# A change to a kernel

A Trainium2 kernel in raw Bass. Each change is traced through the code before it is run; then its result is given, and at the end why.

## The inputs

From the reference program:

~~~python
D_MODEL = 1024
BATCH = 1
SEQ = 256
DEPTH = 1
LRU_WIDTH = 1024
LRU_BLOCKS = 16
LRU_BLOCK_W = LRU_WIDTH // LRU_BLOCKS
CONV_WIDTH = 4
LRU_C = 8.0
HEAD_DIM = 64
N_Q_HEADS = 16
N_KV_HEADS = 4
Q_PER_KV = N_Q_HEADS // N_KV_HEADS
ATTN_WIDTH = N_Q_HEADS * HEAD_DIM
KV_WIDTH = N_KV_HEADS * HEAD_DIM
WINDOW = 128
BLOCK = 128
ROPE_THETA = 10000.0
D_FF = 2816
MACARON_SCALE = 0.5
NORM_EPS = 1e-6
MASK_VALUE = -1e30
IN_WIDTH = 2 * LRU_WIDTH + ATTN_WIDTH + 2 * KV_WIDTH + 2 * D_MODEL
IN_SPLITS = (
    LRU_WIDTH,
    2 * LRU_WIDTH,
    2 * LRU_WIDTH + ATTN_WIDTH,
    2 * LRU_WIDTH + ATTN_WIDTH + KV_WIDTH,
    2 * LRU_WIDTH + ATTN_WIDTH + 2 * KV_WIDTH,
    2 * LRU_WIDTH + ATTN_WIDTH + 2 * KV_WIDTH + D_MODEL,
)
DEPTH_2 = 2
CONV_WIDTH_2 = 512
CONV_GROUPS = 8
CONV_K = 3
MLA_HEADS = 8
MLA_Q_LORA = 256
MLA_KV_LORA = 128
MLA_NOPE = 64
MLA_ROPE = 32
MLA_V = 64
MLA_QK = MLA_NOPE + MLA_ROPE
DIL_PATTERNS = ((128, 1), (512, 4), (2048, 16))
DIL_HEADS = 8
def setup_inputs(seed=0):
    out = dict(first_inputs(seed))
    for name, value in second_inputs(seed + 1).items():
        if name != "x":
            out[name + "_2"] = value
    return out
def setup_inputs(seed=0):
    import zlib
    import numpy as np
    out = dict(_drawn_inputs(seed))
    spreads = {}
    factors = {'lru_b_a': 8.0,
     'lru_b_x': 8.0,
     'attn_sinks': 2.697,
     'ffn2_post_g': 3.133,
     'norm_g_2': 4.304,
     'b_gate_2': 4.319,
     'conv_b_2': 25.754,
     'q_a_norm_g_2': 8.0,
     'kv_a_norm_g_2': 8.0,
     'mla_q_norm_g_2': 8.0,
     'mla_k_norm_g_2': 8.0,
     'dil_q_norm_g_2': 30.447,
     'dil_k_norm_g_2': 30.14}
    for name, (base, spread) in spreads.items():
        noise = np.random.default_rng([zlib.crc32(name.encode()), seed]).standard_normal(out[name].shape)
        drawn = base * np.exp(spread * noise) if base else spread * noise
        out[name] = jnp.asarray(drawn.astype(out[name].dtype))
    for name, factor in factors.items():
        out[name] = (out[name] * factor).astype(out[name].dtype)
    return out
~~~

## The kernel

This version passes the check below. Parts that the changes do not touch are left out, as marked.

~~~python
import math
from contextlib import ExitStack
import concourse.bass as bass
import numpy as np
from concourse import mybir
F32 = mybir.dt.float32
F32R = mybir.dt.float32r
U16 = mybir.dt.uint16
ALU = mybir.AluOpType
ACT = mybir.ActivationFunctionType
AX = mybir.AxisListType
P = 128
SEQ = 256
TOK = SEQ // P
D = 1024
# ... lines 16 to 19 left out
LAYERS = 2
# ... lines 21 to 29 left out
HEAD = 64
# ... lines 31 to 35 left out
MLA_HEADS = 8
NOPE = 64
ROPE2 = 32
QK = NOPE + ROPE2
DIL_HEADS = 8
DIL_GROUPS = 3
# ... lines 42 to 49 left out
FFN_TILES = 6 * FF_STEPS
# ... lines 51 to 55 left out
LAYER_AT = FFN2_AT + FFN_TILES
LAYER_CHUNKS = 22
LAYER_TILES = 4 * LAYER_CHUNKS + 3 + 12 + 8
# ... lines 59 to 70 left out
        at, after = layer_at(layer), layer_at(layer + 1)
# ... lines 72 to 80 left out
        at, s = min(free)
# ... lines 82 to 90 left out
        before = taken.setdefault(p, [])
# ... lines 92 to 109 left out
L_NORM, L_CONVW, L_CONVB, L_QA, L_KVA, L_DQ, L_DK, L_GQ = 0, 8, 20, 24, 26, 27, 30, 33
L_GK = L_GQ + ROPE2
L_GCOL = L_GK + ROPE2
N_LP = L_GCOL + 2
GATE_CHUNKS = 6
def At(base, layer=0, per=0):
    return base + layer * per
class Steps:
    def __init__(self, eng, sem):
        self.eng, self.sem, self.n = eng, sem, 0
    def mark(self, ins):
        ins.then_inc(self.sem, 1)
        self.n += 1
# ... lines 123 to 140 left out
DIL_UNITS = [(0, even_odd(list(range(h, h + 4)))) for h in range(0, DIL_HEADS, 4)] + [
    (1, [h, h + 1]) for h in range(0, DIL_HEADS, 2)]
STRIDE = 2
SUB = P // STRIDE
UNITS1 = [(qt, even_odd(heads)) for qt, heads in units_two_tiles(Q_HEADS)]
UNITS1_BY_DVE = 3
UNITS_MLA = units_two_tiles(MLA_HEADS)
UNITS_LAYER = len(UNITS_MLA) + len(DIL_UNITS)
def block_program(nc, x, x_feat, weights, consts, params1, gains, lru_w, layer_params, gate_bias, out):
    ctx = ExitStack()
    with ctx:
        def sb(name, shape, dt=F32, align=32):
            return ctx.enter_context(nc.sbuf_tensor(name, shape, dt, align_bytes=align))
        def sem(name):
            return ctx.enter_context(nc.semaphore(name))
# ... lines 156 to 162 left out
        y2_hi = sb("y2_hi", [P, KD, SEQ], F32R, ROW)
        y2_lo = sb("y2_lo", [P, KD, SEQ], F32R, ROW)
        res = sb("res", [P, TOK, D])
        norm = sb("norm", [P, TOK, D])
# ... lines 167 to 175 left out
        probs = sb("probs", [P, 1024])
        probs_t = sb("probs_t", [P, 1024])
        planes = sb("planes", [P, 2048], U16)
        swapped = sb("swapped", [P, 2048], U16)
# ... lines 180 to 225 left out
        lp = view(0, N_LP)
        dil_v = view(256, DIL_GROUPS, TOK, 512)
        dil_q = view(3328, 4 * DIL_GROUPS, SEQ)
        dil_k = view(6400, 4 * DIL_GROUPS, SEQ)
# ... lines 230 to 278 left out
        def turned_count(f, i, toks):
            return 4 * f + (1 if i == 0 else i - FF_STEPS + 4) + (toks[0] if len(toks) == 1 else 0)
        def swap_before(f, i):
# ... lines 282 to 291 stand in the diff
            return v.rearrange("p (h n) -> p h n", h=2)
        def hidden_count(f, i, toks):
            return (FF_STEPS + 1) * f + i + 1 + (toks[0] if len(toks) == 1 else 0)
        def pair(fill):
            return psum[:, 2 * (fill % 2):2 * (fill % 2) + 2, :]
        def strided(v):
            return v.rearrange("p (a r) -> p r a", r=STRIDE)
        def grouped(v):
            return v.rearrange("p (r a) -> p r a", r=STRIDE)
        def second_half(fill):
            return pair(fill).rearrange("p b n -> p (b n)")
        def wide(b, n):
            return psum[:, b:8, :].rearrange("p b n -> p (b n)")[:, 0:n]
# ... lines 305 to 313 left out
        hi_ready = sem("hi_ready")
# ... lines 315 to 349 left out
        act_freed = sem("act_freed")
# ... lines 351 to 354 left out
        probs_normed = sem("probs_normed")
        sums_inverted = sem("sums_inverted")
        probs_scaled = sem("probs_scaled")
# ... lines 358 to 366 stand in the diff
        abs_exp = sem("abs_exp")
        rope_ready = sem("rope_ready")
        qk_turned = sem("qk_turned")
# ... lines 370 to 399 left out
        lora_turned = sem("lora_turned")
        lora_hi = sem("lora_hi")
        lora_lo = sem("lora_lo")
        dil_squares = sem("dil_squares")
# ... lines 404 to 410 stand in the diff
        mla_sums = sem("mla_sums")
        mla_rstd = sem("mla_rstd")
        mla_ready = sem("mla_ready")
# ... lines 414 to 431 left out
        def fill_of(chunk):
            return chunk if chunk < 3 else chunk + 2
# ... lines 434 to 437 left out
        def _(sp):
            for t in range(ALL_TILES):
                if t < KD // 2:
                    sp.dma_start(first_pair(t), x_feat[t, :, :]).then_inc(feat_loaded[t], 16)
                if t in SWAPS:
# ... lines 443 to 452 stand in the diff
                if t == 3:
                    for tok in range(TOK):
                        sp.dma_start(res[:, tok, :], x[tok * P:(tok + 1) * P, :]).then_inc(x_loaded[tok], 16)
            done = TOK * (2 + LAYERS)
            sp.wait_ge(x_ready, done + 1)
            sp.dma_start(out[0:P, :], res[:, 0, :]).then_inc(x_stored, 16)
            for h in range(2):
                part = slice(512 * h, 512 * (h + 1))
                sp.wait_ge(x_ready, done + 2 + h)
                sp.dma_start(out[P:2 * P, part], res[:, 1, part]).then_inc(x_stored, 16)
            sp.wait_ge(x_stored, 16 * 3)
# ... lines 464 to 510 left out
        def _(act):
            step = Steps(act, act_step)
            next_tile = 0
            def split_hi(t):
# ... lines 515 to 517 left out
                act.activation(slot(t)[0], raw_place(t), ACT.Copy).then_inc(hi_ready, 1)
# ... lines 519 to 552 left out
            def bank_copies(dst, f0, src, scale, done):
                for b in range(2):
                    act.activation(dst[:, f0 + 2 * b:f0 + 2 * b + 2, :].rearrange("p f s -> p (f s)"),
                                   src[:, 512 * b:512 * (b + 1)], ACT.Copy, scale=scale).then_inc(done, 1)
            def load_gain(n):
                act.dma_start(gain_row, gains[n, :, :]).then_inc(gain_loaded, 16)
            def load_layer(l):
                act.dma_start(lp, layer_params[l, :, :]).then_inc(layer_loaded, 16)
            def swish(f, i, tok, base):
# ... lines 562 to 570 left out
                act.activation(ff_t[:, tok, :], psum[:, gate_bank(i, tok), 0:FF_STEP], ACT.Tanh,
                               scale=ff_scale[:, tok:tok + 1]).then_inc(swish_tanh, 1)
            def hidden_pack(f, i):
                act.wait_ge(hidden_ready, TOK * (FF_STEPS * f + i) + TOK)
                ff = (ff_a, ff_b)[i % 2].rearrange("p a b c -> p (a b c)").bitcast(U16)
                act.activation(ff_planes.rearrange("p (h n) -> p h n", h=2), ff.rearrange("p (n h) -> p h n", h=2),
                               ACT.Copy).then_inc(hidden_packed, 1)
            def hidden_join(f, i):
                act.wait_ge(hidden_swapped, 16 * packed_count(f, i))
                act.wait_ge(hidden_lo, hidden_count(f, i - 1, (0, 1)))
                act.activation(ff_joined.rearrange("p a b -> p (a b)").bitcast(U16).rearrange("p (n h) -> p h n", h=2),
                               ff_swapped.rearrange("p (h n) -> p h n", h=2), ACT.Copy).then_inc(hidden_joined, 1)
            def joined_copy(f, i):
# ... lines 584 to 587 left out
                act.activation(y1_hi[:, h:h + 2, :], ff_joined, ACT.Copy).then_inc(hidden_hi, 1)
            def hidden_copy(f, i, toks):
# ... lines 590 to 592 left out
                act.activation(y1_hi[:, h:h + 2, cols], psum[:, 2, :].rearrange("p (a s) -> p a s", s=SEQ)[:, :, cols],
                               ACT.Copy).then_inc(hidden_hi, 1)
            def block1_scales():
# ... lines 596 to 598 left out
                act.activation(soft[:, 1, :], soft[:, 0, :], ACT.Exp, scale=-1.0).then_inc(abs_exp, 1)
# ... lines 600 to 692 left out
            def probs_copy(u):
# ... lines 694 to 696 left out
                act.activation(probs_t[:, 0:512], psum[:, 4, :], ACT.Copy).then_inc(probs_act, 1)
# ... lines 698 to 715 left out
            act.activation(kv_tok, pair(F_KV), ACT.Copy).then_inc(act_freed, 1)
# ... lines 717 to 725 left out
            def heads_copy(e):
                v, part = head_bank(e)
                act.wait_ge(values_ready, (1, 2, 4, 6)[e])
                act.activation(y2_hi[part], v, ACT.Copy).then_inc(heads_hi, 1)
# ... lines 730 to 734 left out
            def tanh_part(half, which):
                act.wait_ge(ri_ready, 2 * half + which + 1)
                fill = (F_R0, F_I0, F_R1, F_I1)[2 * half + which]
                dst = lru_i if which else lru_a
# ... lines 739 to 742 left out
                ins.then_inc(act_freed, 1)
# ... lines 744 to 754 left out
            for c in range(2, MIX_CHUNKS - 2):
                t = At(MIX_AT + 4 * c)
                u = c - 6
                if c == 5:
                    act.wait_ge(qk_turned, 1)
                    act.activation(q_t[:, 0:4, :].rearrange("p a s -> p (a s)"), wide(4, 1024), ACT.Copy,
                                   scale=HEAD ** -0.5).then_inc(q_copied, 1)
                if 0 <= u - 1 < len(UNITS1):
                    probs_copy(At(u))
                if c == 7:
                    chunk_done(t)
                    act.activation(gelu[:, 4:8, :], pair(F_GATE1).rearrange("p b (f s) -> p (b f) s", s=SEQ), ACT.Copy
                                   ).then_inc(act_freed, 1)
# ... lines 768 to 771 left out
                if c in (2, 3):
                    h = c - 2
                    act.activation(q_tok[:, :, h * 512:(h + 1) * 512], pair(F_Q0 + h), ACT.Copy).then_inc(act_freed, 1)
                if c in (4, 5):
                    h = c - 4
                    act.activation(xb[:, 4 * h:4 * h + 4, CONV1 - 1:XB_W],
                                   pair(F_XB0 + h).rearrange("p b (f s) -> p (b f) s", s=SEQ), ACT.Copy
                                   ).then_inc(act_freed, 1)
                    act.wait_ge(edge_cleared, 1)
                    act.wait_ge(*freed(F_XB0 + h))
                    for f in range(4 * h, 4 * h + 4):
                        ins = act.activation(xc[:, f, :], xb[:, f, 0:SEQ], ACT.Identity,
                                             scale=par[:, B_CONVW + f:B_CONVW + f + 1],
                                             bias=par[:, B_CONVB + f:B_CONVB + f + 1])
                    ins.then_inc(conv_begun, 1)
                if c == 6:
                    act.activation(gelu[:, 0:4, :], pair(F_GATE0).rearrange("p b (f s) -> p (b f) s", s=SEQ), ACT.Copy
                                   ).then_inc(act_freed, 1)
# ... lines 790 to 794 left out
                if 8 <= c <= 11:
                    j = c - 8
                    act.activation(gate_t[:, j // 2, :, (j % 2) * 512:(j % 2 + 1) * 512],
                                   pair((F_GL0, F_GL1, F_GA0, F_GA1)[j]), ACT.Tanh, scale=0.5).then_inc(act_freed, 1)
                if c == 5:
                    act.wait_ge(qk_turned, 2)
                    act.activation(k_t.rearrange("p a s -> p (a s)"), psum[:, 4, :], ACT.Copy).then_inc(k_copied, 1)
                if c == 8:
# ... lines 803 to 806 left out
                    act.activation(lru_e.rearrange("p f s -> p (f s)"), lru_e.rearrange("p f s -> p (f s)"),
                                   ACT.Tanh, scale=GELU_C * GELU_A).then_inc(gelu_tanh, 1)
                if c == 9:
                    act.wait_ge(decay_ready, 2)
                    act.wait_ge(gelu_ready, 2)
                    act.activation(lru_e.rearrange("p f s -> p (f s)"), lru_a.rearrange("p f s -> p (f s)"),
                                   ACT.Square).then_inc(decay_squared, 1)
# ... lines 814 to 832 left out
                if c == 9:
                    act.wait_ge(sqrt_arg, 1)
                    flat = lru_e.rearrange("p f s -> p (f s)")
                    act.activation(flat, flat, ACT.Sqrt, scale=0.25).then_inc(sqrt_done, 1)
# ... lines 837 to 861 left out
            for l in range(LAYERS):
                base = At(LAYER_AT, l, LAYER_TILES)
# ... lines 864 to 869 left out
                rows_mla = [[(j * P * (qt + 1), (j + 1) * P * (qt + 1), qt * MLA_HEADS + h)
                             for j, h in enumerate(heads)] for qt, heads in UNITS_MLA]
                rows_dil = [[(j * SEQ * (qt + 1), (j + 1) * SEQ * (qt + 1), qt * DIL_HEADS + min(heads) + j)
# ... lines 873 to 915 stand in the diff
                        chunk_done(t)
                        up = psum[:, 4:8, :].rearrange("p b (h n) -> p (b h) n", n=P)
                        act.activation(qk[:, :, MLA_HEADS:, 0:NOPE],
                                       up[:, :, 0:NOPE].rearrange("p (t h) n -> p t h n", t=TOK), ACT.Copy
                                       ).then_inc(up_copied, 1)
                        act.activation(mla_v.rearrange("p t (h n) -> p (t h) n", n=HEAD), up[:, :, NOPE:P],
                                       ACT.Copy).then_inc(up_copied, 1)
                    if c != 3 and c < LAYER_CHUNKS + 1:
                        chunk_done(t)
                    if c == 1:
                        z = norm[:, 0, :].rearrange("p (t n) -> p t n", t=TOK)
                        for n, (lo, hi) in enumerate(((0, 256), (256, 384))):
# ... lines 928 to 932 left out
                        act.activation(z[:, :, 0:416], pair(0)[:, :, 0:416], ACT.Copy).then_inc(act_freed, 1)
# ... lines 934 to 941 left out
                    if c == 8:
                        act.activation(dil_v[:, 0, :, :], pair(fill_of(c - 1)), ACT.Copy).then_inc(act_freed, 1)
                    if c in (9, 10):
# ... lines 945 to 947 left out
                        act.activation(dil_v[(high, low)[c - 9], 2, :, :], filled[high], ACT.Copy
                                       ).then_inc(act_freed, 1)
                    if c in (11, 12):
                        z = norm[:, c - 11, :].rearrange("p (t n) -> p t n", t=TOK)
                        act.activation(z, pair(fill_of(c - 1)), ACT.Tanh, scale=0.5).then_inc(silu_tanh, 1)
                    if c == 13:
                        act.wait_ge(scores_ready, At(UB + 3, l, UNITS_LAYER))
                        act.activation(a_c, pair(fill_of(c - 1)).rearrange("p b (f s) -> p (b f) s", s=SEQ), ACT.Copy
                                       ).then_inc(act_freed, 1)
                    if c == 16:
                        act.activation(a_z, pair(fill_of(c - 1)).rearrange("p b (f s) -> p (b f) s", s=SEQ), ACT.Tanh,
                                       scale=0.5).then_inc(silu_tanh, 1)
# ... lines 960 to 962 left out
                    if 17 <= c <= 22:
                        i = c - 17
                        pre = ga_t[:, i // 2, :, (i % 2) * 512:(i % 2 + 1) * 512]
# ... lines 966 to 973 stand in the diff
                            gain = lp[:, L_QA + k:L_QA + k + 1]
                            act.activation(y2_hi[:, 4 + k, :], wide(4, 1024)[:, k * SEQ:(k + 1) * SEQ], ACT.Copy,
                                           scale=gain).then_inc(lora_hi, 1)
                    if c == 4:
                        act.activation(qk_sq, qk, ACT.Square).then_inc(mla_squares, 1)
                    if 0 <= u < UNITS_LAYER:
                        exps(At(UB + u + 1, l, UNITS_LAYER), rows2[u])
                    refill(t + 2)
                    if c == 8:
                        for r in range(2):
                            act.wait_ge(mla_turned, At(r + 1, l, 4))
                            act.activation(mla_t[0:QK, 4 * r:4 * r + 4, :].rearrange("p h s -> p (h s)"),
                                           wide((6, 4)[r % 2], 1024)[0:QK, :], ACT.Copy,
                                           scale=lp[0:QK, L_GCOL + r // 2:L_GCOL + r // 2 + 1]
                                           ).then_inc(mla_copied, 1)
                    refill(t + 3)
                    if 0 <= u < UNITS_LAYER:
# ... lines 991 to 994 left out
                    if c == 8:
                        for r in range(2, 4):
                            act.wait_ge(mla_turned, At(r + 1, l, 4))
                            act.activation(mla_t[0:QK, 4 * r:4 * r + 4, :].rearrange("p h s -> p (h s)"),
                                           wide((6, 4)[r % 2], 1024)[0:QK, :], ACT.Copy,
                                           scale=lp[0:QK, L_GCOL + r // 2:L_GCOL + r // 2 + 1]
                                           ).then_inc(mla_copied, 1)
# ... lines 1002 to 1008 stand in the diff
                        chunk_done(t + 6)
                        for tok in range(TOK):
                            act.activation(qk[:, tok, 0:MLA_HEADS, :].rearrange("p h n -> p (h n)"),
                                           wide(2 * ((3 + tok) % 2), MLA_HEADS * QK), ACT.Copy).then_inc(act_freed, 1)
# ... lines 1013 to 1016 left out
                    if c == 17:
                        act.wait_ge(ya_ready, At(1, l, 1))
                        act.activation(y1_hi[:, 0:4, :], a_z, ACT.Copy, scale=0.5).then_inc(ya_hi, 1)
                        if l + 1 < LAYERS:
# ... lines 1021 to 1043 left out
            act.wait_ge(layer_loaded, 16 * LAYERS)
        @block.vector
        def _(dve):
# ... lines 1047 to 1074 left out
            def pre_scale(n, tok):
                dve.wait_ge(pre_loaded[n], 16)
                if n == 2:
                    dve.wait_ge(x_ready, TOK * (n - 1) + tok + 1)
                    dve.tensor_tensor(norm[:, tok, :], res[:, tok, :], pre_rows[n], ALU.mult).then_inc(pre_scaled, 1)
# ... lines 1080 to 1211 left out
            def probs_copy(u, blocks):
                dve.wait_ge(probs_turned, u)
                if u == 4:
                    dve.tensor_copy(probs_t[:, 0:512], psum[:, 4, :]).then_inc(probs_act, 1)
                n = (blocks - 4) * P
                dve.tensor_copy(probs_t[:, 512:512 + n], psum[:, 5, 0:n]).then_inc(probs_dve, 1)
# ... lines 1218 to 1453 left out
            refill(FFN2_AT, 1)
            ffn(1, FFN2_AT)
            step.restart()
# ... lines 1457 to 1463 stand in the diff
                x_rest(3 + l, 1)
                for q in range(1, 4):
                    refill(base + q)
                def z_of(n):
                    return norm[:, n, :].rearrange("p (t n) -> p t n", t=TOK)
                def dil_sum(j):
                    dve.wait_ge(dil_squares, At(j + 1, l, 6))
                    at = 8 + 16 * (j % 2)
                    dve.tensor_reduce(squares[:, at:at + 16], probs[:, :].rearrange("p (h n) -> p h n", n=HEAD), AX.X,
                                      ALU.add).then_inc(dil_sums, 1)
                def dil_norm(j):
                    at = 8 + 16 * (j % 2)
                    dve.wait_ge(dil_rstd, At(j + 1, l, 6))
                    dve.wait_ge(*freed(fill_of(1 + j), l))
                    z = norm[:, (j + 1) % 2, :].rearrange("p (h n) -> p h n", n=HEAD)
                    dve.tensor_tensor(z, z, rstd[:, at:at + 16].unsqueeze(2).broadcast_to([P, 16, HEAD]), ALU.mult
                                      ).then_inc(dil_normed, 1)
# ... lines 1481 to 1494 left out
                def gate_heads(u, qt, gate, residues=1):
                    dve.wait_ge(values_ready, At(UB + u, l, UNITS_LAYER))
# ... lines 1497 to 1502 left out
                def normalise(u):
# ... lines 1504 to 1506 left out
                    dve.wait_ge(exp_done, At(UB + u + 1, l, UNITS_LAYER))
# ... lines 1508 to 1511 left out
                def add_product(m, h):
                    part = slice(h * 512, (h + 1) * 512)
                    dve.wait_ge(gate_squashed, At(2 * m + h + 1, l, GATE_CHUNKS))
                    fill = fill_of(LAYER_CHUNKS) + 2 * m + h
# ... lines 1516 to 1522 left out
                        return
                    for n in range(0, 512, 256):
                        half = merged2[:, :, h * 512 + n:h * 512 + n + 256]
# ... lines 1526 to 1539 stand in the diff
                    if c == 14:
                        dve.wait_ge(weights_used, t)
                        dve.wait_ge(*freed(fill_of(12), l))
                        step.link(dve.tensor_tensor(conv_in[:, :, CONV2 - 1:], a_c,
                                                    pair(fill_of(13)).rearrange("p b (f s) -> p (b f) s", s=SEQ),
                                                    ALU.mult))
                        dve.sem_inc(dve_freed, 1)
                    if c == 15:
                        conv2((1, 2))
                        dve.wait_ge(weights_used, t)
                        step.link(dve.tensor_tensor(a_y, a_y,
                                                    pair(fill_of(14)).rearrange("p b (f s) -> p (b f) s", s=SEQ),
# ... lines 1552 to 1560 left out
                    if 17 <= c <= 22:
# ... lines 1562 to 1565 left out
                        for tok in (1, 0):
                            step.mark(dve.tensor_tensor(ga_t[:, i // 2, tok, half], ga_t[:, i // 2, 0, half],
                                                        pair(fill_of(c - 1))[:, tok, :], ALU.add))
# ... lines 1569 to 1573 left out
                    if 4 <= c <= 7:
                        dil_sum(c - 2)
                    if 0 <= u < UNITS_LAYER:
                        un = At(UB + u + 1, l, UNITS_LAYER)
# ... lines 1578 to 1591 stand in the diff
                                    probs[:, part], dil_dist[:, SEQ * qt:SEQ * qt + width], -head_slope(h),
                                    wide(4, 1024)[:, part], ALU.mult, ALU.add))
                            step.sync()
                            negated_max(len(heads), width).then_inc(max_ready, 1)
                    refill(t + 1)
                    if 1 <= u <= UNITS_LAYER:
                        probs_join(u - 1)
                    if 0 <= u < UNITS_LAYER:
# ... lines 1600 to 1612 left out
                    if c == 2:
                        dil_sum(0)
                        for k in range(3):
                            dve.wait_ge(lora_hi, At((2, 2, 3)[k], l, 3))
                            rest(y2_lo[:, 4 + k, :], wide(4, 1024)[:, k * SEQ:(k + 1) * SEQ],
                                 lp[:, L_QA + k:L_QA + k + 1], y2_hi[:, 4 + k, :]).then_inc(lora_lo, 1)
# ... lines 1619 to 1627 left out
                    if c == 10 + UNITS_LAYER:
                        gate_heads(UNITS_LAYER, 1, gate_of(1), STRIDE).then_inc(values_read, 1)
# ... lines 1630 to 1651 left out
                    if c == 6:
                        for n, at in enumerate((L_GQ, L_GK)):
                            part = qk[:, :, n * MLA_HEADS:(n + 1) * MLA_HEADS, NOPE:]
                            gain = lp[:, at:at + ROPE2].unsqueeze(1).unsqueeze(1)
# ... lines 1656 to 1672 left out
                    if c == 15:
                        gate_heads(5, 0, gate_of(1), STRIDE).then_inc(values_read, 1)
# ... lines 1675 to 1694 left out
                dve.tensor_tensor(res[:, 0, :], res[:, 0, :], wide(4, D), ALU.add).then_inc(x_ready, 1)
                if l + 1 < LAYERS:
# ... lines 1697 to 1702 left out
                    dve.tensor_tensor(res[:, 1, :], res[:, 1, :], wide(6, D), ALU.add).then_inc(x_ready, 1)
# ... lines 1704 to 1715 left out
        def _(pe):
# ... lines 1717 to 1772 left out
            def turn(out_, in_):
                return pe.transpose(out_, in_, ident)
# ... lines 1775 to 1914 left out
            def values1(u):
# ... lines 1916 to 1926 left out
                ins.then_inc(values_ready, 1)
# ... lines 1928 to 2035 left out
            for l in range(LAYERS):
                base = At(LAYER_AT, l, LAYER_TILES)
                UB = len(UNITS1)
# ... lines 2039 to 2046 left out
                def dil_items(qt, heads, g):
# ... lines 2048 to 2050 left out
                    for res in range(STRIDE if g else 1):
                        for n in [m + half * b for m in range(half) for b in range(2)]:
                            h = heads[n]
                            r = slice(HEAD * (h % 2), HEAD * (h % 2 + 1))
                            rows = wide(4, 1024)[:, n * width:(n + 1) * width]
                            q_, k_ = dil_q[r, 4 * g + h // 2, qt * P:(qt + 1) * P], dil_k[r, 4 * g + h // 2, :]
# ... lines 2057 to 2059 left out
                            own = slice(SUB * res, SUB * (res + 1))
                            parts = rows[own, P * (qt + 1):].rearrange("p (x a) -> p x a", a=SUB)
                            if qt == 0:
                                out_ = parts[:, g - 1, :]
                            elif g == 1:
                                out_ = parts[:, 0::3, :]
                            else:
                                out_ = parts[:, 1:3, :].rearrange("p x a -> p (x a)")
# ... lines 2068 to 2074 stand in the diff
                        pe.wait_ge(values_read, At(2, l, 4))
                    if u < len(UNITS_MLA):
                        qt, heads = UNITS_MLA[u]
                        for n in range(0, len(heads), 2):
                            ins = head_pair(heads[n], qt, [(s_, mla_v[:, s_, :]) for s_ in range(qt + 1)],
                                            (n * (qt + 1), (n + 1) * (qt + 1)))
                    else:
                        qt, heads = DIL_UNITS[u - len(UNITS_MLA)]
                        for n in range(0, len(heads) // 2):
                            ins = dil_pair(min(heads) + 2 * n, qt, (n, n + len(heads) // 2))
                    ins.then_inc(values_ready, 1)
                def head_pair(h, qt, blocks, first):
                    out_ = psum[:, 6 + qt, (h // 2) * P:(h // 2 + 1) * P]
                    for n, (b, v) in enumerate(blocks):
                        for i in range(2):
                            cols = slice((h + i) * HEAD, (h + i + 1) * HEAD)
                            at = (first[i] + b) * P
                            ins = pe.matmul(out_[i * HEAD:(i + 1) * HEAD, :], v[:, cols], probs_t[:, at:at + P],
                                            start=n == 0, stop=n == len(blocks) - 1)
                    return ins
                def dil_pair(h, qt, places):
                    out_ = psum[:, 6 + qt, (h // 2) * P:(h // 2 + 1) * P]
                    blocks = [(s_, dil_v[:, 0, s_, :], slice(0, P)) for s_ in range(qt + 1)]
                    blocks += [(qt + 1 + t, dil_v[:, 1 + t, res, :], slice(SUB * res, SUB * (res + 1)))
                               for t in range(qt + 1) for res in range(STRIDE)]
                    for n, (b, v, own) in enumerate(blocks):
                        for i in range(2):
                            cols = slice((h + i) * HEAD, (h + i + 1) * HEAD)
                            at = ((2 * (qt + 1)) * places[i] + b) * P
                            ins = pe.matmul(out_[i * HEAD:(i + 1) * HEAD, own], v[:, cols],
# ... lines 2105 to 2124 stand in the diff
                        pe.wait_ge(mla_copied, At(r - 1, l, 4))
                    for j in range(4):
                        for tok in range(TOK):
                            ins = turn(wide(b, 1024)[0:QK, j * SEQ + tok * P:j * SEQ + (tok + 1) * P],
# ... lines 2129 to 2131 left out
                for c in range(2, LAYER_CHUNKS):
                    t = chunk_at(base, c)
                    u = c - 9
                    fill = fill_of(c)
                    fill_ready(fill, l)
                    for q in range(4):
                        if 10 <= c <= 15:
                            dense_features(t + q, q, pair(fill))
                        elif 8 <= c <= 9:
                            dense_strided(t + q, q, pair(fill))
                        else:
                            dense(t + q, (x_hi, x_lo), (2 * q, 2 * q + 1), 512,
                                  lambda tok, n0, n1: pair(fill)[:, tok, :], q == 0, q == 3)
                        if c == 2 and q == 1:
                            pe.wait_ge(lora_ready, At(1, l, 1))
                            z = norm[:, 0, :].rearrange("p (t n) -> p t n", t=TOK)
                            for f in range(3):
                                for tok in range(TOK):
# ... lines 2150 to 2161 stand in the diff
                            turn_mla(3)
                        if q == 0 and 0 <= u < UNITS_LAYER:
                            if u:
# ... lines 2165 to 2177 stand in the diff
                            for k in range(2):
                                if tok == 0:
                                    pe.wait_ge(hi_ready, t + 5 + k)
                                ins = rows_product(t + (4 + k), tok, (y2_hi[:, 4:, :], y2_lo[:, 4:, :]), (k,),
                                                   MLA_HEADS * QK,
                                                   lambda tok_, n0, n1: wide(2 * ((3 + tok_) % 2), 1024)[:, n0:n1],
# ... lines 2184 to 2190 stand in the diff
                    out_ = second_half(fill_of(LAYER_CHUNKS) + 4) if half else wide(4, 1024)
                    for f in range(4):
                        if f % 2 == 0:
                            pe.wait_ge(merged_ready, At(3 + 2 * half + f // 2, l, 4))
                        for tok in range(TOK):
                            ins = turn(out_[:, f * SEQ + tok * P:f * SEQ + (tok + 1) * P],
# ... lines 2197 to 2249 left out
    for at in (xbr, gate, g_lru, g_attn):
# ... lines 2251 to 2268 left out
        for at in [dq + 1024] + [dk + 512 * g for g in range(3)] + [dv + 512 * g for g in range(3)] + [
                b_z, c_z, a_c, a_x, a_b, a_z] + [gates + 512 * g for g in range(GATE_CHUNKS)]:
# ... lines 2271 to 2289 left out
    at = C_DIL
# ... lines 2291 to 2300 left out
    for at, half in ((C_ROPE1, HALF), (C_ROPE2, ROPE2 // 2)):
# ... lines 2302 to 2351 left out
~~~

## The check

Each version is built for the chip and then run in the instruction-level simulator with its race detector on. The run must end, and the outputs must be finite and agree with the reference within bounds. A version can fail by a data race, a semaphore race, a deadlock, NaN or inf, wrong values, a read of memory that it has not written, or a refusal by the build. The simulator fills memory that was never written with NaN and refuses most reads of bytes that still belong to an earlier tile.

## Change 1, to the kernel above

~~~diff
--- before.py
+++ after.py
@@ -282,10 +282,15 @@
             ahead = (13 if i == 1 else 14) if f == 0 and i < 4 else 17
             return At(FFN1_AT, f, FFN2_AT - FFN1_AT) + 6 * i - 2 + ahead
         SWAPS = {swap_before(f, i): packed_count(f, i) for f in range(2) for i in range(1, FF_STEPS - 2)}
-        def unit_count(u, l):
-            return At(u + 1, l, UNITS_LAYER)
-        UNIT_SWAPS = {At(LAYER_AT, l, LAYER_TILES) + 52 + 15 * u // 4: unit_count(u, l)
-                      for l in range(LAYERS) for u in range(UNITS_LAYER)}
+        def dil_job(j, l):
+            return At(j + 1, l, 2 * DIL_GROUPS + UNITS_LAYER)
+        def unit_job(u, l):
+            return dil_job(2 * DIL_GROUPS + u, l)
+        DIL_SWAP_AT = (22, 32, 36, 40, 44, 48)
+        LAYER_SWAPS = {At(LAYER_AT, l, LAYER_TILES) + 52 + 15 * u // 4: unit_job(u, l)
+                       for l in range(LAYERS) for u in range(UNITS_LAYER)}
+        LAYER_SWAPS.update({At(LAYER_AT, l, LAYER_TILES) + at: dil_job(j, l)
+                            for l in range(LAYERS) for j, at in enumerate(DIL_SWAP_AT)})
         def by_word(v):
             return v.rearrange("p (n h) -> p h n", h=2)
         def by_plane(v):
@@ -358,9 +363,9 @@
         probs_turned = sem("probs_turned")
         probs_act = sem("probs_act")
         probs_dve = sem("probs_dve")
-        probs_packed = sem("probs_packed")
-        probs_swapped = sem("probs_swapped")
-        probs_joined = sem("probs_joined")
+        planes_packed = sem("planes_packed")
+        planes_swapped = sem("planes_swapped")
+        planes_joined = sem("planes_joined")
         values_ready = sem("values_ready")
         values_read = sem("values_read")
         fold_ready = sem("fold_ready")
@@ -404,7 +409,6 @@
         dil_sums = sem("dil_sums")
         dil_rstd = sem("dil_rstd")
         dil_normed = sem("dil_normed")
-        dil_turned = sem("dil_turned")
         dil_copied = sem("dil_copied")
         up_copied = sem("up_copied")
         mla_squares = sem("mla_squares")
@@ -443,10 +447,10 @@
                     sp.wait_ge(hidden_packed, SWAPS[t])
                     sp.dma_start_transpose(ff_swapped.rearrange("p (b s) -> p b s", s=P), ff_planes
                                            ).then_inc(hidden_swapped, 16)
-                if t in UNIT_SWAPS:
-                    sp.wait_ge(probs_packed, UNIT_SWAPS[t])
+                if t in LAYER_SWAPS:
+                    sp.wait_ge(planes_packed, LAYER_SWAPS[t])
                     sp.dma_start_transpose(swapped.rearrange("p (b s) -> p b s", s=P), planes[:, :]
-                                           ).then_inc(probs_swapped, 16)
+                                           ).then_inc(planes_swapped, 16)
                 if PLACE_LAST[t] is not None:
                     sp.wait_ge(lo_ready, PLACE_LAST[t] + 1)
                 sp.dma_start(raw_place(t), weights[t, :, :]).then_inc(raw_loaded[PLACE[t]], 16)
@@ -873,43 +877,43 @@
                              for j in range(len(heads))] for qt, heads in DIL_UNITS]
                 rows2 = rows_mla + rows_dil
                 UB = len(UNITS1)
+                def sorted_rows(v):
+                    return v.rearrange("p (f t s) -> p t f s", f=4, t=TOK)
                 def dil_evict(j):
-                    z = norm[:, (j + 1) % 2, :].rearrange("p (t n) -> p t n", t=TOK)
-                    if j >= 2:
-                        act.wait_ge(dil_turned, At(j - 1, l, 6))
                     if j == 1:
                         act.wait_ge(lora_turned, At(1, l, 1))
-                    act.activation(z, pair(fill_of(1 + j)), ACT.Copy).then_inc(act_freed, 1)
+                    if j >= 2:
+                        act.wait_ge(planes_packed, dil_job(j - 2, l))
+                    act.activation(sorted_rows(norm[:, (j + 1) % 2, :]),
+                                   pair(fill_of(1 + j)).rearrange("p t (f s) -> p t f s", s=P), ACT.Copy
+                                   ).then_inc(act_freed, 1)
                 def dil_square(j):
-                    z = norm[:, (j + 1) % 2, :].rearrange("p (t n) -> p t n", t=TOK)
                     if j:
                         act.wait_ge(dil_sums, At(j, l, 6))
                     act.wait_ge(*freed(fill_of(1 + j), l))
-                    act.activation(probs[:, :].rearrange("p (t n) -> p t n", t=TOK), z, ACT.Square
-                                   ).then_inc(dil_squares, 1)
-                def dil_copy(j):
-                    act.wait_ge(dil_turned, At(j + 1, l, 6))
-                    dst, g = (dil_q, j) if j < 3 else (dil_k, j - 3)
-                    gain = lp[:, (L_DQ, L_DK)[j // 3] + g:(L_DQ, L_DK)[j // 3] + g + 1]
-                    turned = wide(4, 1024).rearrange("p (f s) -> p f s", f=4)
-                    dst = dst[:, 4 * g:4 * g + 4, :]
-                    if j < 3:
-                        dst = dst.rearrange("p f (h r a) -> p (f h) r a", r=STRIDE, a=SUB)
-                        turned = turned.rearrange("p f (h a r) -> p (f h) r a", r=STRIDE, a=SUB)
-                    elif g:
+                    act.activation(probs[:, :], norm[:, (j + 1) % 2, :], ACT.Square).then_inc(dil_squares, 1)
+                def planes_pack(job, words):
+                    if job > 1:
+                        act.wait_ge(planes_joined, job - 1)
+                    act.activation(by_plane(planes), by_word(words.bitcast(U16)), ACT.Copy).then_inc(planes_packed, 1)
+                def dil_pack(j):
+                    act.wait_ge(dil_normed, At(j + 1, l, 6))
+                    planes_pack(dil_job(j, l), norm[:, (j + 1) % 2, :])
+                def key_gain(j):
+                    act.wait_ge(planes_joined, dil_job(j, l))
+                    g = j - DIL_GROUPS
+                    dst = dil_k[:, 4 * g:4 * g + 4, :]
+                    turned = probs_t.rearrange("p (f s) -> p f s", f=4)
+                    if g:
                         dst = dst.rearrange("p f (r a) -> p f r a", r=STRIDE)
                         turned = turned.rearrange("p f (a r) -> p f r a", r=STRIDE)
-                    act.activation(dst, turned, ACT.Copy, scale=gain).then_inc(dil_copied, 1)
+                    act.activation(dst, turned, ACT.Copy, scale=lp[:, L_DK + g:L_DK + g + 1]).then_inc(dil_copied, 1)
                 def probs_pack(u):
                     act.wait_ge(probs_normed, At(UNITS1_BY_DVE + u + 1, l, UNITS_LAYER))
-                    if unit_count(u, l) > 1:
-                        act.wait_ge(probs_joined, unit_count(u, l) - 1)
-                    act.activation(by_plane(planes), by_word(probs.bitcast(U16)), ACT.Copy).then_inc(probs_packed, 1)
+                    planes_pack(unit_job(u, l), probs[:, :])
                 for c in range(1, LAYER_CHUNKS + 2):
                     t = chunk_at(base, c)
                     u = c - 9
-                    if c == 4:
-                        dil_copy(1)
                     if c > 1:
                         refill(t)
                     if c == 3:
@@ -966,8 +970,10 @@
                         act.wait_ge(*freed(fill_of(c - 1), l))
                         act.activation(pre, pre, ACT.Tanh, scale=0.5).then_inc(gate_squashed, 1)
                     refill(t + 1)
-                    if 5 <= c <= 8:
-                        dil_copy(c - 3)
+                    if 7 <= c <= 9:
+                        key_gain(c - 4)
+                    if 4 <= c <= 8:
+                        dil_pack(c - 3)
                     if c == 2:
                         act.wait_ge(lora_turned, At(1, l, 1))
                         for k in range(3):
@@ -1002,7 +1008,7 @@
                     if c == 2:
                         chunk_done(t + 4)
                         dil_evict(1)
-                        dil_copy(0)
+                        dil_pack(0)
                         dil_square(1)
                         refill(t + 4)
                         refill(t + 5)
@@ -1457,7 +1463,8 @@
             for l in range(LAYERS):
                 base = At(LAYER_AT, l, LAYER_TILES)
                 dve.wait_ge(layer_loaded, At(16, l, 16))
-                step.mark(dve.tensor_scalar(lp[:, L_DQ:L_DQ + 3], lp[:, L_DQ:L_DQ + 3], HEAD ** -0.5, None, ALU.mult))
+                step.mark(dve.scalar_tensor_tensor(lp[:, L_DK:L_DK + 3], lp[:, L_DQ:L_DQ + 3], HEAD ** -0.5,
+                                                   lp[:, L_DK:L_DK + 3], ALU.mult, ALU.mult))
                 step.mark(dve.tensor_scalar(lp[:, L_GCOL:L_GCOL + 1], lp[:, L_GCOL:L_GCOL + 1], QK ** -0.5, None, ALU.mult))
                 if l:
                     refill(base)
@@ -1526,14 +1533,32 @@
                         dve.tensor_tensor(half, half, merge_tmp2[:, :, n:n + 256], ALU.add).then_inc(merged_ready, 1)
                 UB = len(UNITS1)
                 def probs_join(u):
-                    dve.wait_ge(probs_swapped, 16 * unit_count(u, l))
+                    dve.wait_ge(planes_swapped, 16 * unit_job(u, l))
                     dve.wait_ge(values_ready, At(UB + u, l, UNITS_LAYER))
-                    dve.tensor_copy(by_word(probs_t.bitcast(U16)), by_plane(swapped)).then_inc(probs_joined, 1)
+                    if u == 0:
+                        dve.wait_ge(dil_copied, At(3, l, 3))
+                    dve.tensor_copy(by_word(probs_t.bitcast(U16)), by_plane(swapped)).then_inc(planes_joined, 1)
+                def dil_join(j):
+                    dve.wait_ge(planes_swapped, 16 * dil_job(j, l))
+                    if j >= DIL_GROUPS:
+                        dve.wait_ge(values_ready, At(UB, l, UNITS_LAYER))
+                        if j > DIL_GROUPS:
+                            dve.wait_ge(dil_copied, At(j - DIL_GROUPS, l, 3))
+                        dve.tensor_copy(by_word(probs_t.bitcast(U16)), by_plane(swapped)).then_inc(planes_joined, 1)
+                        return
+                    dst = dil_q[:, 4 * j:4 * j + 4, :].rearrange("p f s -> p (f s)").bitcast(U16)
+                    dst = dst.rearrange("p (f r a h) -> p h f r a", f=8, r=STRIDE, h=2)
+                    src = swapped.rearrange("p (h f a r) -> p h f r a", h=2, f=8, r=STRIDE)
+                    for h in range(2):
+                        ins = dve.tensor_copy(dst[:, h], src[:, h])
+                    ins.then_inc(planes_joined, 1)
                 for c in range(1, LAYER_CHUNKS + 2):
                     t = chunk_at(base, c)
                     u = c - 9
                     if c > 1:
                         refill(t)
+                    if 4 <= c <= 9:
+                        dil_join(c - 4)
                     if c == 11 or c == 12:
                         dve.wait_ge(silu_tanh, At(c - 10, l, 3))
                         gated(z_of(c - 11), z_of(c - 11), fill_of(c - 1)).then_inc(dve_freed, 1)
@@ -1578,14 +1603,14 @@
                         if u < len(UNITS_MLA):
                             qt, heads = UNITS_MLA[u]
                             if u:
-                                dve.wait_ge(probs_packed, unit_count(u - 1, l))
+                                dve.wait_ge(planes_packed, unit_job(u - 1, l))
                             mask_scores(un, qt, len(heads), mask_causal)
                             negated_max(len(heads), P * (qt + 1)).then_inc(max_ready, 1)
                         else:
                             qt, heads = DIL_UNITS[u - len(UNITS_MLA)]
                             width = SEQ * (qt + 1)
                             dve.wait_ge(scores_ready, un)
-                            dve.wait_ge(probs_packed, unit_count(u - 1, l))
+                            dve.wait_ge(planes_packed, unit_job(u - 1, l))
                             for n, h in enumerate(heads):
                                 part = slice(n * width, (n + 1) * width)
                                 step.mark(dve.scalar_tensor_tensor(
@@ -2068,7 +2093,7 @@
                             items.append((out_, q_[:, own], k_[:, P * res:P * res + SUB * (qt + 1)]))
                     return items
                 def unit_values(u):
-                    pe.wait_ge(probs_joined, unit_count(u, l))
+                    pe.wait_ge(planes_joined, unit_job(u, l))
                     if u == 3:
                         pe.wait_ge(values_read, At(1, l, 4))
                     if u == 5:
@@ -2105,20 +2130,6 @@
                                             probs_t[:, at + own.start:at + own.stop], start=n == 0,
                                             stop=n >= len(blocks) - STRIDE, skip_group_check=True)
                     return ins
-                def turn_dil(j):
-                    pe.wait_ge(dil_normed, At(j + 1, l, 6))
-                    if j == 0:
-                        pe.wait_ge(lora_lo, At(3, l, 3))
-                    else:
-                        pe.wait_ge(dil_copied, At(j, l, 6))
-                    if j == 1:
-                        pe.wait_ge(up_copied, At(2, l, 2))
-                    z = norm[:, (j + 1) % 2, :].rearrange("p (t n) -> p t n", t=TOK)
-                    for f in range(4):
-                        for tok in range(TOK):
-                            ins = turn(wide(4, 1024)[:, f * SEQ + tok * P:f * SEQ + (tok + 1) * P],
-                                       z[:, tok, f * P:(f + 1) * P])
-                    ins.then_inc(dil_turned, 1)
                 def turn_mla(r):
                     b = (6, 4)[r % 2]
                     if r >= 2:
@@ -2150,12 +2161,10 @@
                                     ins = turn(wide(4, 1024)[:, f * SEQ + tok * P:f * SEQ + (tok + 1) * P],
                                                z[:, tok, f * P:(f + 1) * P])
                             ins.then_inc(lora_turned, 1)
-                        if 5 <= c <= 7 and q == 1 or c == 8 and q == 0:
-                            turn_dil(c - 3)
                         if c == 8 and q == 1:
                             pe.wait_ge(mla_ready, At(1, l, 1))
+                            pe.wait_ge(up_copied, At(2, l, 2))
                             turn_mla(0)
-                            pe.wait_ge(dil_copied, At(6, l, 6))
                             turn_mla(1)
                         if c == 8 and q == 2:
                             turn_mla(2)
@@ -2165,13 +2174,14 @@
                                 pe.wait_ge(max_ready, At(UB + u, l, UNITS_LAYER))
                             else:
                                 pe.wait_ge(mla_copied, At(4, l, 4))
+                            if u == len(UNITS_MLA):
+                                pe.wait_ge(dil_copied, At(3, l, 3))
                             scores(u, unit_items(u))
                         if q == 0 and 2 <= u <= UNITS_LAYER + 1:
                             unit_values(u - 2)
-                    if c in (2, 3):
-                        turn_dil(c - 2)
                     if c == 2:
                         pe.wait_ge(*freed(1, l))
+                        pe.wait_ge(lora_lo, At(2, l, 3))
                         for tok in range(TOK):
                             if tok:
                                 pe.wait_ge(*freed(2, l))
@@ -2184,7 +2194,7 @@
                                                    k == 0, k == 1)
                                 if tok:
                                     ins.then_inc(weights_used, 1)
-                        pe.wait_ge(dil_copied, At(1, l, 6))
+                        pe.wait_ge(lora_lo, At(3, l, 3))
                         dense(t + 6, (y2_hi[:, 6:, :], y2_lo[:, 6:, :]), (0,), 1024,
                               lambda tok, n0, n1: wide(4 + 2 * tok, 1024)[:, n0:n1], True, True)
                 def turn_merged(half):
~~~

### Trace

1. The hunks, in order.
 - Swap table: `dil_job`, `unit_job` and `LAYER_SWAPS` replace `unit_count` and `UNIT_SWAPS`; six more transposes per layer go through `planes` and `swapped`.
 - Semaphores: `probs_packed/swapped/joined` become `planes_*`; `dil_turned` goes.
 - SP: the new dict and names.
 - ACT helpers: `dil_evict` stores `norm` in (f t s) order; `dil_square` runs flat; `planes_pack`, `dil_pack` and `key_gain` replace `dil_copy`.
 - ACT loop: `key_gain` at c 7..9, `dil_pack` at c 2 and 4..8.
 - DVE: gains are folded into L_DK; `dil_join` runs at c 4..9; `probs_join(0)` gains a wait; the mask waits are renamed.
 - PE: `turn_dil` and its waits go; new waits on `lora_lo`, `up_copied` and `dil_copied`.

2. Job numbers. The units are 3 of MLA and `DIL_UNITS` 2+4, so `UNITS_LAYER` = 9 (three MLA units is inferred from the two-tile rule). A layer holds 15 jobs: dil 1..6, units 7..15; layer 1 starts at 16. Swap tiles are 22, 32, 36, 40, 44, 48, then 52, 55, 59, 63, 67, 70, 74, 78, 82. None collide, and tile order equals job order, so SP waits 1, 2, ..., 15 and `planes_swapped` reaches 16·job exactly for each.

3. Is the transpose the same data? `dil_evict` writes `p (f t s)`, so word block f*2+t holds token tile t, features f*128..+127. `planes` holds half h in block h*8+f*2+t. After the transpose, `swapped[p, h, (f t), s]` is feature p, token t*128+s. For queries, source `(h f a r)` with f=8 and destination `(f r a h)` sort each 128 tokens by residue, as the old `(h r a)`/`(h a r)` pair did. Each half is an AP of [P,8,2,64], three free dims. For keys, words reach `probs_t` as (f, 256 tokens), and `key_gain` applies the old `(a r)` to `(r a)` order for g>0 and a plain copy for g=0. The orders agree.

4. Does the statistic follow the reordering? `dil_square` writes flat squares, `dil_sum` reduces 16 groups of 64, `dil_norm` multiplies the same 16 groups. A head's 64 features stay contiguous inside s of 128, so each group is one head and token.

5. Gains. Old: q times DQ·HEAD^-0.5 and k times DK, per feature partition. New: k times DQ·HEAD^-0.5·DK, q bare. The dot product over features is unchanged. `key_gain` reads L_DK after `planes_joined`, which DVE increments after its gain instruction in queue order, so that read is ordered.

6. Buffer reuse of `planes` and `swapped`. `planes_pack` for job>1 waits `planes_joined >= job-1`. The join of job-1 waited for the full 16 of its transpose, so `planes` was read and `swapped` consumed. SP's next transpose waits the pack. In `dil_join` the increment sits on the second of two DVE copies; the Trainium skill states that VectorE queues are strict FIFO, so the first copy is done by then. Closed.

7. `norm` reuse. `dil_evict(j)` for j>=2 overwrites slot (j+1)%2, last packed by job j-2, and waits `planes_packed` for it. That pack is earlier on ACT: pack(0) at c=2, pack(1) at c=4. The evict call itself is in left-out lines; its fill index allows c = j+2, where evict(3) at c=5 follows pack(1). At c=11 ACT overwrites slot 0 after `key_gain(5)` waited join 6, which follows pack(5).

8. `probs_t`. `dil_join(3)` at c=7 waits `values_ready >= At(UB,l,9)`, every earlier unit. join(4) and join(5) wait `dil_copied` 1 and 2 plus 3l. `probs_join(0)` waits 3+3l, the last `key_gain`. Each overwrite follows its readers.

9. PSUM after `turn_dil` is gone. Banks 4-5 hold the lora turn (768 columns). The row products read y2 slots 4 and 5 behind `lora_lo` 2, which implies `lora_hi` 2. The dense product into banks 4-5 and 6-7 waits `lora_lo` 3, so ACT and DVE have finished reading banks 4-5. Then ACT reads banks 4-7 with two `up_copied` increments. The next printed writer is `turn_mla(0)` at c=8, and it now waits `up_copied` 2; `turn_mla(1)` into banks 4-5 follows on PE. `turn_mla(2)` and (3) keep their `mla_copied` waits. Banks 6-7 from the layer before: DVE's `x_ready` adds precede its `lora_lo` work in its queue. No gap appears.

10. Does PE read complete queries and keys? Scores at u=3 wait `dil_copied` 3+3l; `key_gain(5)` waited job 6, after the DVE joins that wrote `dil_q`. On layer 1, `dil_join(0)` follows DVE's layer-0 `scores_ready` waits, so the old queries have been read.

11. Deadlock between the pack and SP: can ACT reach each pack before needing a tile behind its swap? Chunk tiles are 4c, plus 3 from c=3. pack(0) comes after refill(11) with its swap at 22. pack(1) at c=4 comes after refill(20), swap 32; pack(5) after refill(36), swap 48: 12 apart. Units passed with about 8 to 10 apart, so this direction has more room.

12. The other direction: DVE stops in join(1) at c=5 after refill(23), while SP must place tiles up to 31, behind `lo_ready` of earlier tiles. The old `probs_join(0)` stopped after refill(44) with its swap at 52, a distance of 8; the new distance is 9, one tile tighter. The depths of slots and raw places are left out. Swaps were set 13 tiles ahead of their chunk, which suggests a depth well over 9, but that is not proven here.

13. Cycles between ACT and DVE. pack(j) needs join(j-1), at the top of DVE's chunk j+3, the same chunk as the pack, and that join needs only pack(j-1) from an earlier chunk. `key_gain(3)` at c=7 needs join(3) at c=7, whose pack was at c=6; join(4) at c=8 needs `key_gain(3)`. join(5) at c=9 needs `key_gain(4)`, from ACT's c=8. At c=2, PE waits for less than before, so `lora_lo` cannot newly block it. The chain moves forward.

14. Legality. The 16-bit strided copies stay within SBUF, and the transpose has the shape and SP queue of the unit swaps. `dil_evict` uses three free dims on both sides. `scalar_tensor_tensor` takes two SBUF inputs at the same start partition, so the quadrant hazard in the Trainium skill on VectorE does not arise.

15. The riskiest new access is the shared `probs_t` and `swapped` traffic, closed by `planes_joined` job-1 and `dil_copied`; the remaining doubt is the weight-ring depth of step 12. The forecast is a pass.

Verdict before the run: it passes the check (chance of passing: 77 in 100).

### Result

The version passed the check. It also gave the right result on a Trainium2 chip.

## Why change 1 passed

A near version failed with a data race:

~~~text
RaceCondition: Single-core race (core 0)
READ(y2_hi) without proper synchronization with prior op WRITE(y2_hi) which is Activation instruction #493, but this READ is only synchronized with Activation instructions through #490.
Prior Instruction I-2364 : ACT Activation wait:S[lora_turned]>=1 out=[dt.float32r@y2_hi_set+1024:[[2048, 128], [1, 256]]] in=[dt.float32@psum_set+2048:[[4096, 128], [1, 256]], 0, dt.float32@arena_set+24:[[21760, 128], [1, 1]], 0] func=ActivationFunctionType.Copy  update:S[lora_hi]++1
[cut]
~~~

From that version to this one:

~~~diff
--- before.py
+++ after.py
@@ -287,5 +287,5 @@
         def unit_job(u, l):
             return dil_job(2 * DIL_GROUPS + u, l)
-        DIL_SWAP_AT = (23, 27, 32, 36, 40, 44)
+        DIL_SWAP_AT = (22, 32, 36, 40, 44, 48)
         LAYER_SWAPS = {At(LAYER_AT, l, LAYER_TILES) + 52 + 15 * u // 4: unit_job(u, l)
                        for l in range(LAYERS) for u in range(UNITS_LAYER)}
@@ -883,4 +883,6 @@
                     if j == 1:
                         act.wait_ge(lora_turned, At(1, l, 1))
+                    if j >= 2:
+                        act.wait_ge(planes_packed, dil_job(j - 2, l))
                     act.activation(sorted_rows(norm[:, (j + 1) % 2, :]),
                                    pair(fill_of(1 + j)).rearrange("p t (f s) -> p t f s", s=P), ACT.Copy
@@ -2180,4 +2182,5 @@
                     if c == 2:
                         pe.wait_ge(*freed(1, l))
+                        pe.wait_ge(lora_lo, At(2, l, 3))
                         for tok in range(TOK):
                             if tok:
~~~

The place most easily broken is PE's low-rank row products at c == 2. The change deletes `turn_dil`, and with it `pe.wait_ge(lora_lo, At(3, l, 3))`, which stood ahead of them in the passing kernel. They read `y2_hi` and `y2_lo` slots 4 and 5. ACT writes the `y2_hi` slots with `lora_hi`; DVE writes `y2_lo` after waiting `lora_hi`.

The new `pe.wait_ge(lora_lo, At(2, l, 3))` restores the order: both of the first two `rest` calls wait for `lora_hi` 2, so `lora_lo` 2 (5 in layer 1) means both slots are complete in both tensors. The third slot has its own `lora_lo` 3 wait before `dense`.

The near version lacks the first of these waits. Its message names I-2364, an ACT copy at offset 1024 of `y2_hi`, which is slot 4 (4 × 256), updating `lora_hi`. The unordered read is not named in the part shown; it is likely the first row product, ordered after ACT only through #490, and which wait gave that order is not shown.

The rule comes from the message: a read must be synchronized with the write before it. The page on the architecture agrees that engines synchronize only through semaphores.

The trace in hindsight. The forecast was right. Step 9 decided it: the row products sit "behind `lora_lo` 2, which implies `lora_hi` 2", the wait the near version lacked.

False: step 12, "Swaps were set 13 tiles ahead of their chunk". On the trace's own numbering the unit swaps lead their chunks by 13 for the first, 12 for the next four and 11 for the last four. Step 13, "that join needs only pack(j-1)": joins 3 to 5 also wait `values_ready`, and joins 4 and 5 wait `dil_copied`; the trace adds the latter in its next words.

The run settles step 12's doubt about ring depth: no deadlock occurred. Steps 2, 7, 11 and 12 rested partly on left-out lines (unit count, evict calls, refill placing, depth).

To carry over. When a change deletes a block on one engine's queue, list the semaphore waits in it and check which later reads on that queue relied on them, here the row products' reads of `y2_hi` and `y2_lo` behind the deleted `lora_lo` wait.
